# A change to a kernel

A Trainium2 kernel in Tile. Each change is traced through the code before it is run; then its result is given, and at the end why.

## The inputs

From the reference program:

~~~python
D_MODEL = 1024
BATCH = 1
SEQ = 256
DEPTH = 2
N_MIXERS = 2
N_POOL_LAYERS = (DEPTH + 1) // 2
N_DN_LAYERS = DEPTH // 2
RMS_EPS = 1e-6
POOL_WINDOWS = (2, 4, 8, 16)
POOL_GROUPS = len(POOL_WINDOWS)
POOL_GROUP_DIM = D_MODEL // POOL_GROUPS
DN_HEAD_DIM = 128
DN_HEADS = D_MODEL // DN_HEAD_DIM
DN_KEY_DIM = DN_HEADS * DN_HEAD_DIM
DN_CONV = 4
DN_CHUNK = 64
DN_IN_DIM = 4 * DN_KEY_DIM + 2 * DN_HEADS
DENSE_FF = 2816
N_EXPERTS = 8
TOP_K = 2
EXPERT_FF = 3584
DEPTH_2 = 1
MEM_LEN = 256
HD = 64
SB_HEADS = 8
FOX_HEADS = 8
MEM_HEADS = 4
MEM_HD = 128
D_SB = SB_HEADS * HD
D_FOX = FOX_HEADS * HD
D_MEM = MEM_HEADS * MEM_HD
N_BRANCH = 3
D_FF = 4 * D_MODEL
BLOCK_Q = 128
EPS = 1e-6
NEG_INF = -1e30
SPLITS = (D_SB, D_SB, D_SB, D_FOX, D_FOX, D_FOX, FOX_HEADS, D_MEM, N_BRANCH * D_MODEL)
D_IN = sum(SPLITS)
_drawn_inputs = setup_inputs
def setup_inputs(seed=0):
    out = dict(first_inputs(seed))
    for name, value in second_inputs(seed + 1).items():
        if name != "x":
            out[name + "_2"] = value
    return out
def setup_inputs(seed=0):
    import zlib
    import numpy as np
    out = dict(_drawn_inputs(seed))
    spreads = {}
    factors = {'g_mix_norm_2': 5.423,
     'g_mem_norm_2': 8.0,
     'g_fox_q_2': 8.0,
     'g_fox_k_2': 8.0,
     'g_mem_q_2': 8.0,
     'g_mem_k_2': 8.0,
     'g_mlp_norm_2': 9.36}
    for name, (base, spread) in spreads.items():
        noise = np.random.default_rng([zlib.crc32(name.encode()), seed]).standard_normal(out[name].shape)
        drawn = base * np.exp(spread * noise) if base else spread * noise
        out[name] = __import__('jax').numpy.asarray(drawn.astype(out[name].dtype))
    for name, factor in factors.items():
        out[name] = (out[name] * factor).astype(out[name].dtype)
    return out
~~~

## The kernel

This version passes the check below. Parts that the changes do not touch are left out, as marked.

~~~python
import math
from contextlib import ExitStack, contextmanager, nullcontext
import numpy as np
import concourse.bass as bass
import concourse.tile as tile
from concourse import mybir
from concourse._compat import with_exitstack
F32 = mybir.dt.float32
F32R = mybir.dt.float32r
BF16 = mybir.dt.bfloat16
I32 = mybir.dt.int32
AF = mybir.ActivationFunctionType
OP = mybir.AluOpType
AX = mybir.AxisListType
PSUM = bass.MemoryType.PSUM
D = 1024
NT = 256
KD = D // 128
FF0 = 2816
FF1 = 4096
NE = 8
FE = 3584
FFC = (1024, 1024, 1024, 512)
# ... lines 24 to 35 left out
def tblk(name, c0, k=KD, w=128):
    return (name, "t", c0, k, w)
def nrow(name, r0, c0, w, k=1):
    return (name, "n", r0, c0, w, k)
# ... lines 40 to 47 left out
def plan_first():
# ... lines 49 to 53 left out
    for c0 in (0, 512):
        u += [nrow("w_mem_kv_2", k, c0, 512, 2) for k in range(0, KD, 2)]
# ... lines 56 to 63 left out
def plan_moe():
    u, last = [], []
    for e in range(NE):
        f0 = 0
        for w in FFC:
# ... lines 69 to 74 left out
def plan_second():
    w = "w_in_2"
    u = [tblk(w, OFF_FL, KD, 8)]
    def nat(c0):
        return [nrow(w, j, c0, 512, 2) for j in range(0, KD, 2)]
# ... lines 80 to 88 left out
    for c0 in (OFF_FQ, OFF_FK, OFF_FV, OFF_MQ):
        u += nat(c0)
# ... lines 91 to 106 left out
def pack_tiles(units, cap, first=()):
    tiles, cur, n = [], [], 0
    for u in units:
        c = unit_cols(u)
        if n + c > (first[len(tiles)] if len(tiles) < len(first) else cap):
# ... lines 112 to 117 left out
def lay_unit(inp, u):
    w = inp[u[0]][0]
    kind = u[1]
    if kind == "t":
        _, _, c0, k, n = u
        return w[:k * 128, c0:c0 + n].reshape(k, 128, n).transpose(1, 0, 2).reshape(128, k * n)
    if kind == "n":
        _, _, r0, c0, n, k = u
        return w[r0 * 128:(r0 + k) * 128, c0:c0 + n].reshape(k, 128, n).transpose(1, 0, 2).reshape(128, k * n)
    if kind == "g":
        return w[u[2]].reshape(2, 128, 256).transpose(1, 0, 2).reshape(128, 512)
    _, _, e, r, c0, n = u
    return w[e, r * 128:(r + 1) * 128, c0:c0 + n]
def lay_stream(inp, units, cap, first=()):
    tiles = pack_tiles(units, cap, first)
    out = np.empty(128 * sum(n for _, n in tiles), np.float32)
# ... lines 134 to 143 left out
def const_cols():
    p = np.arange(128)[:, None]
    f = np.arange(128)[None, :]
    parts = {}
    parts["ident"] = (p == f)
# ... lines 149 to 151 left out
    parts["ones"] = np.ones((128, 128))
    parts["ones2"] = (p // 64 == f // 64)
    parts["negi"] = np.where(p <= f, 0.0, NEG)
    parts["negs"] = np.where(p < f, 0.0, NEG)
    parts["negc"] = np.where(p >= f, 0.0, NEG)
    parts["iota"] = f + 0 * p
    for s in (1, 2, 4, 8, 16, 32, 64):
        parts["lv%d" % s] = ((p // s) == (f // s) + 1) & ((p // (2 * s)) == (f // (2 * s)))
    parts["m1t"] = ((f // 1) == (p // 1) + 1) & ((p // 2) == (f // 2))
    parts["lt8"] = np.broadcast_to((np.arange(8)[None, :] < np.arange(8)[:, None]).reshape(1, 64), (128, 64))
    icnt = np.zeros((128, 8))
    for g, w in enumerate((2, 4, 8, 16)):
        for t in range(2):
            icnt[:, t * 4 + g] = 1.0 / np.minimum(np.arange(t * 128, t * 128 + 128) + 1, w)
    parts["icnt"] = icnt
    return {k: np.ascontiguousarray(v, dtype=np.float32) for k, v in parts.items()}
# ... lines 168 to 174 stand in the diff
    out = np.zeros((128, 4, 2, 256), np.float32)
    for g, w in enumerate((2, 4, 8, 16)):
        cnt = np.minimum(t + 1, w)
        for sc in range(2):
            d = t - (s + sc * 128)
            out[:, g, sc] = ((d >= 0) & (d < w)) * 1.0 - (d == 0) * cnt
    return out.reshape(128, 2048)
def small_cols(inp):
    parts = {}
# ... lines 184 to 187 left out
    parts["fqg"] = np.concatenate([fq, fq]).reshape(128, 1)
    parts["fkg"] = np.concatenate([fk, fk]).reshape(128, 1)
    parts["mqg"] = inp["g_mem_q_2"][0].reshape(128, 1)
    parts["mkg"] = inp["g_mem_k_2"][0].reshape(128, 1)
    parts["rw"] = inp["moe_router_w"][0].reshape(KD, 128, NE).transpose(1, 0, 2).reshape(128, KD * NE)
    for n, a in (("dtb", "dn_dt_bias"), ("alog", "dn_a_log"), ("rb", "moe_router_b"), ("bf", "b_forget_2")):
        parts[n] = np.broadcast_to(inp[a][0].reshape(1, 8), (128, 8))
# ... lines 195 to 197 left out
def lay_inputs(inputs):
    inp = {k: np.asarray(v) for k, v in inputs.items()}
    rows = np.stack([inp["norm_mix_g"][0], inp["norm_ffn_g"][0], inp["norm_mix_g"][1], inp["norm_ffn_g"][1],
# ... lines 201 to 203 left out
    return {
        "x": np.ascontiguousarray(inp["x"][0]),
        "mem": np.ascontiguousarray(inp["mem_2"][0]),
        "rows": np.ascontiguousarray(rows),
        "small": np.ascontiguousarray(np.concatenate([sm[n] for n, _ in SMALL_COLS], axis=1)),
        "cst": np.concatenate([v for v in const_cols().values()], axis=1),
        "band": band_const(),
        "slots": slot_const(),
# ... lines 212 to 216 left out
def cs(c):
    return slice(c * 128, (c + 1) * 128)
class Stream:
    def __init__(self, kb, units, src, cap, first=(), spare=()):
        self.kb, self.src, self.cap = kb, src, cap
        self.raw = None
        self.tiles = pack_tiles(units, cap, first)
# ... lines 224 to 258 left out
    def nxt(self, expect=None):
# ... lines 260 to 265 left out
        with self.kb.held():
            nc.scalar.copy(hi[:, :n], raw)
            eng.tensor_tensor(lo[:, :n], raw, hi[:, :n].bitcast(F32), op=OP.subtract)
        return hi, lo
class KB:
    def __init__(self, ctx, tc, I, out):
        self.ctx, self.tc, self.I, self.out = ctx, tc, I, out
# ... lines 273 to 275 left out
    def pool(self, name, bufs=1, **kw):
        return self.tc.tile_pool(name=name, bufs=bufs, reuse_waits="tile", **kw)
    def setup(self, wsp):
        nc, I = self.nc, self.I
# ... lines 280 to 287 left out
        x = I["x"].rearrange("(c p) d -> p c d", p=128)
# ... lines 289 to 294 left out
        nc.sync.dma_start(ct[:, :128], I["cst"][:, :128])
        self.C = {}
# ... lines 297 to 306 left out
        self.st = Stream(self, plan_first(), I["w_first"], RAW_D)
        self.stm = Stream(self, plan_moe(), I["w_moe"], RAW_M, FIRST_M)
        self.st2 = Stream(self, plan_second(), I["w_second"], RAW_D, spare=SPARE_2)
        def rest():
            nc.sync.dma_start(ct[:, 128:], I["cst"][:, 128:])
            nc.sync.dma_start(st, I["small"])
# ... lines 313 to 317 left out
    def row(self, i):
        g = self.gp.tile([128, D], F32, name="grow", bufs=2)
        r = self.I["rows"]
        self.nc.sync.dma_start(g, bass.AP(tensor=r.tensor, offset=r.offset + i * D, ap=[[0, 128], [1, D]]))
        return g
    def mm3(self, out, l, r, first, last):
        mm = self.nc.tensor.matmul
        mm(out, l[0], r[0], start=first, stop=False)
        mm(out, l[0], r[1], start=False, stop=False)
        mm(out, l[1], r[0], start=False, stop=last)
    def split_ps(self, hi, lo, ps):
        self.last_hi = self.nc.scalar.copy(hi, ps)
# ... lines 330 to 332 left out
    def first(self, ins, others):
# ... lines 334 to 352 left out
    def guess(self, y, x):
        self.nc.vector.tensor_scalar(y.bitcast(I32), x.bitcast(I32), -0.5, float(0x5F3759DF), op0=OP.mult, op1=OP.add)
    def rsqrt(self, x, pool, cols, name="rq"):
        V = self.nc.vector
# ... lines 357 to 365 left out
        V, pool = self.nc.vector, self.sp
# ... lines 367 to 380 left out
    def square(self, x, out, pool=None):
        j = pool.tile([128, 512], F32, name="junk2", bufs=2) if pool else self.gp.tile([128, 512], F32, name="junk")
        self.last_sq = self.nc.scalar.activation(j, x, AF.Square, scale=1.0 / 32, accum_out=out)
# ... lines 384 to 388 left out
        (self.r if r is None else r)[c] = self.rsqrt1(t, "r%d" % c)
    def norm_t(self, h, g, pool, ps, dst=None, name="xn", tname="xT", tag="pt", r=None, tpool=None, prio=1000,
# ... lines 391 to 397 left out
        for c in range(2):
            with self.soon(prio):
                for q in range(2):
                    sl = slice(q * 512, (q + 1) * 512)
                    self.last_xn = nc.vector.scalar_tensor_tensor(xn[:, c, sl], h[:, c, sl], r[c], g[:, sl],
                                                                  op0=OP.mult, op1=OP.mult)
                    if late and c == 0 and q == 1:
                        self.first(self.last_xn, late)
                    p = ps.tile([128, 4, 128], F32, name=tag)
                    for j in range(4):
                        nc.tensor.transpose(p[:, j], xn[:, c, (4 * q + j) * 128:(4 * q + j + 1) * 128], self.C["ident"])
                    if tight and c == 1 and q == 1:
                        self.first(self.last_xn, los)
# ... lines 411 to 420 left out
    def rows_acc(self, ws, xs, acc, first, last):
        for c in range(2):
            for i, (w, x) in enumerate(zip(ws, xs)):
                for n in range(2):
                    self.mm3(acc[c][n], (x[0][:, c * 128:(c + 1) * 128], x[1][:, c * 128:(c + 1) * 128]),
                             (w[0][:, n * 512:(n + 1) * 512], w[1][:, n * 512:(n + 1) * 512]),
                             first and i == 0, last and i == len(ws) - 1)
    def small_n(self, st, xT, name, n, pool, ps, tag="pt"):
# ... lines 429 to 431 left out
        for k in range(KD):
            ks = slice(k * n, (k + 1) * n)
            self.mm3(p[:n], (w[0][:, ks], w[1][:, ks]), (xT[0][:, k], xT[1][:, k]), k == 0, k == KD - 1)
        t = pool.tile([n, NT], F32, name="sm%d" % n)
        nc.scalar.copy(t, p[:n])
        p = ps.tile([128, 2, n], F32, name=tag)
        for c in range(2):
            nc.tensor.transpose(p[:, c], t[:, cs(c)], self.C["ident"][:n, :n])
        return p
    def lin_n(self, st, xT, acc, name, k=KD, group=4):
        for j in range(0, k, group):
            ws = [st.nxt(name) for _ in range(group)]
            xs = [(xT[0][:, j + i], xT[1][:, j + i]) for i in range(group)]
            self.rows_acc(ws, xs, acc, j == 0, j + group == k)
    def acc_tiles(self, ps):
        return [[ps.tile([128, 512], F32, name="acc%d%d" % (c, n)) for n in range(2)] for c in range(2)]
    def add_acc(self, acc):
        self.late = []
        for c in range(2):
            with self.soon(1000):
                for n in range(2):
                    s = self.h[:, c, n * 512:(n + 1) * 512]
                    ins = self.nc.vector.tensor_tensor(s, acc[c][n], s, op=OP.add)
# ... lines 455 to 457 left out
    def pool_layer(self, st):
        nc, tc, I = self.nc, self.tc, self.I
        with self.pool("pl", 1) as pl, self.pool("plps", 4, space=PSUM) as ps, \
                self.pool("placc", 1, space=PSUM) as pa:
            xn, xT = self.norm_t(self.h, self.g0, pl, ps)
            acc = self.acc_tiles(pa)
            self.lin_n(st, xT, acc, "pool_w_in")
            self.rest()
            band = pl.tile([128, 4, 2, NT], F32, name="band")
            nc.sync.dma_start(band, I["band"].rearrange("p (g s t) -> p g s t", g=4, s=2))
            bandr = pl.tile([128, 4, 2, NT], F32R, name="bandr")
            nc.scalar.copy(bandr, band)
            uh = pl.tile([128, 2, D], F32R, name="uh")
            ul = pl.tile([128, 2, D], F32R, name="ul")
            for c in range(2):
                for n in range(2):
                    s = slice(n * 512, (n + 1) * 512)
                    self.split_ps(uh[:, c, s], ul[:, c, s], acc[c][n])
            mh = pl.tile([128, KD, NT], F32R, name="mh", tag="xTh")
            ml = pl.tile([128, KD, NT], F32R, name="ml", tag="xTl")
            for b in range(0, KD, 2):
                p = ps.tile([128, 2, NT], F32, name="pt")
                for r in range(2):
                    ch = slice((b + r) * 128, (b + r + 1) * 128)
# ... lines 482 to 487 left out
            wg = [st.nxt("pool_w_group") for _ in range(4)]
            for c in range(2):
                for q in range(2):
                    p = ps.tile([128, 2, NT], F32, name="pt")
                    for r in range(2):
                        gi = 2 * q + r
                        for k in range(2):
                            self.mm3(p[:, r], (mh[:, 2 * gi + k, c * 128:(c + 1) * 128],
                                               ml[:, 2 * gi + k, c * 128:(c + 1) * 128]),
                                     (wg[gi][0][:, k * 256:(k + 1) * 256], wg[gi][1][:, k * 256:(k + 1) * 256]),
# ... lines 498 to 506 left out
    def ffn(self, st, row, pairs, up, down, gate=None, last=False, at=-1, extra=None):
        nc, tc = self.nc, self.tc
        with self.pool("ff", 1) as pl, self.pool("ffps", 4, space=PSUM) as ps, \
                self.pool("ffacc", 1, space=PSUM) as pa:
# ... lines 511 to 514 left out
            acc = self.acc_tiles(pa)
            prev = None
            def block(name):
                p = ps.tile([128, 2, NT], F32, name="pt")
# ... lines 519 to 521 left out
            for i in range(pairs + 1):
                cur = None
                if i == at:
                    with self.behind():
                        extra(ps)
                if i < pairs:
                    t = pl.tile([128, 2, NT], F32, name="hid", bufs=2)
                    if gate:
                        pg = block(gate)
                        nc.scalar.activation(t, pg, AF.Silu)
                        pu = block(up)
                        nc.vector.tensor_tensor(t, pu, t, op=OP.mult)
                    else:
                        pu = block(up)
# ... lines 536 to 541 left out
                if prev:
                    ws = [st.nxt(down) for _ in range(2)]
                    self.rows_acc(ws, [(prev[0][:, r], prev[1][:, r]) for r in range(2)], acc, i == 1, i == pairs)
                prev = cur
            if not last:
                self.add_acc(acc)
                return
            o = self.out.rearrange("(c p) d -> p c d", p=128)
            for c in range(2):
                for n in range(2):
                    sl = slice(n * 512, (n + 1) * 512)
                    nc.vector.tensor_tensor(self.h[:, c, sl], acc[c][n], self.h[:, c, sl], op=OP.add)
                    (nc.sync, nc.scalar)[n].dma_start(o[:, c, sl], self.h[:, c, sl])
    def deltanet(self, st):
        tc = self.tc
        with self.pool("dn", 1) as pl, self.pool("dnps", 2, space=PSUM) as pa, \
                self.pool("dnpm", 1, space=PSUM) as pm:
# ... lines 559 to 565 left out
    def dn_decay(self, st, xT, pl, pm):
        nc, C = self.nc, self.C
        mm = nc.tensor.matmul
        V = nc.vector
# ... lines 570 to 575 left out
        nc.scalar.activation(e, e, AF.Exp, scale=-1.0)
        V.tensor_scalar(e, e, 1.0, None, op0=OP.add)
# ... lines 578 to 586 left out
        nc.scalar.copy(gc, p)
# ... lines 588 to 594 left out
        V.tensor_tensor(ekd, p, gc, op=OP.subtract)
        nc.scalar.activation(ekd, ekd, AF.Exp)
        return beta, gd, gc, ngc, egc, ekd
    def dn_core(self, st, xT, dec, pl, wk, pa, pm):
        nc, C = self.nc, self.C
        mm = nc.tensor.matmul
        V = nc.vector
        beta, gd, gc, ngc, egc, ekd = dec
        def proj(part, hp):
            ps = pa.tile([128, 2, NT], F32, name="pt")
# ... lines 605 to 607 left out
        def conv(part, hp, y):
            ps = proj(part, hp)
            for r in range(2):
                blk = part * 8 + 2 * hp + r
                cw = C["conv"][:, blk * 4:blk * 4 + 4]
                nc.scalar.activation(y[:, r], ps[:, r], AF.Copy, scale=cw[:, 3:4])
# ... lines 614 to 617 left out
            nc.scalar.activation(y, y, AF.Silu)
        def normed(part, hp, y):
            p = pm.tile([128, 4, 128], F32, name="pn", bufs=2)
            for i, (r, c) in enumerate(CH):
                nc.tensor.transpose(p[:, i], y[:, r, cs(c)], C["ident"])
# ... lines 623 to 632 left out
            for i, (r, c) in enumerate(CH):
                nc.tensor.transpose(p[:, r, cs(c)], n[:, i], C["ident"])
            nc.scalar.copy(y, p)
            if part == 1:
                kd = wk.tile([128, 2, 128], F32, name="kdec", bufs=4)
                for r in range(2):
                    h = 2 * hp + r
                    nc.scalar.activation(kd[:, r], n[:, 2 * r], AF.Copy, scale=ekd[:, 0, h:h + 1])
# ... lines 641 to 665 left out
        for hp in range(4):
# ... lines 667 to 669 left out
            nc.scalar.activation(z, proj(3, hp), AF.Silu)
            outs.append((self.dn_out(hp, prep[hp], vT, wk, pm, beta, egc), z))
        oT = (pl.tile([128, KD, NT], F32R, name="oTh", tag="xTh"), pl.tile([128, KD, NT], F32R, name="oTl", tag="xTl"))
        acc = [[pm.tile([128, 512], F32, name="pn", bufs=2) for n in range(2)],
               [pm.tile([128, 512], F32, name="pm%d" % n) for n in range(2)]]
        for hp in range(4):
            o, z = outs[hp]
            p = pa.tile([128, 4, 128], F32, name="pt")
            for i in range(4):
                nc.tensor.transpose(p[:, i], o[:, i], C["ident"])
# ... lines 680 to 682 left out
            ws = [st.nxt("dn_w_out") for _ in range(2)]
            xs = [(oT[0][:, 2 * hp + i], oT[1][:, 2 * hp + i]) for i in range(2)]
            self.rows_acc(ws, xs, acc, hp == 0, hp == 3)
        self.add_acc(acc)
    def softplus(self, out, x, pool, shape):
        nc, V = self.nc, self.nc.vector
# ... lines 689 to 692 left out
        nc.scalar.activation(e, e, AF.Exp, scale=-1.0)
        V.tensor_scalar(u, e, 1.0, None, op0=OP.add)
        V.tensor_scalar(d, u, -1.0, None, op0=OP.add)
        V.tensor_tensor(d, e, d, op=OP.subtract)
        nc.scalar.activation(e, u, AF.Ln)
        V.reciprocal(u, u)
        V.tensor_tensor(d, d, u, op=OP.mult)
        V.tensor_tensor(e, e, d, op=OP.add)
        V.scalar_tensor_tensor(out, x, 0.0, e, op0=OP.max, op1=OP.add)
    def dn_solve(self, hp, qT, kT, wk, pm, beta, dt):
        nc, C = self.nc, self.C
        mm, V = nc.tensor.matmul, nc.vector
# ... lines 705 to 719 left out
        V.tensor_tensor(QK, p, dt, op=OP.mult)
# ... lines 721 to 723 left out
        V.tensor_tensor(W, b4(C["ident"]), W, op=OP.subtract)
        for s, Q in self.lev.items():
# ... lines 726 to 730 left out
            for i in range(4):
                nc.tensor.transpose(p[:, i], W[:, i], C["ident"])
            nc.scalar.copy(packed(T), even(p))
# ... lines 734 to 741 left out
            r = slice(0, Q.shape[2])
# ... lines 743 to 746 left out
    def dn_out(self, hp, prep, vT, wk, pm, beta, egc):
        nc, C = self.nc, self.C
        mm, V = nc.tensor.matmul, nc.vector
# ... lines 750 to 753 left out
        for i, (r, c) in enumerate(CH):
            nc.tensor.transpose(p[:, i], vT[:, r, cs(c)], C["ident"])
        v = wk.tile([128, 4, 128], F32, name="vnat", bufs=1)
        nc.scalar.copy(v, p)
# ... lines 758 to 761 left out
        for r in range(2):
            h = 2 * hp + r
            nc.scalar.activation(vn[:, 2 * r], p[:, r], AF.Copy, scale=beta[:, 0, h:h + 1])
# ... lines 765 to 767 left out
        S = wk.tile([128, 2, 128], F32, name="state")
        nc.scalar.copy(S, p[:, :2])
# ... lines 770 to 775 left out
        for r in range(2):
            h = 2 * hp + r
            nc.scalar.activation(qs[:, r], p[:, r], AF.Copy, scale=egc[:, 1, h:h + 1])
            nc.scalar.activation(qs[:, 2 + r], p[:, 2 + r], AF.Copy, scale=egc[:, 1, h:h + 1])
# ... lines 780 to 783 left out
        for r in range(2):
            h = 2 * hp + r
            nc.scalar.activation(vn[:, 2 * r + 1], p[:, r], AF.Copy, scale=beta[:, 1, h:h + 1])
# ... lines 787 to 790 left out
        for r in range(2):
            nc.scalar.copy(o[:, 2 * r], p[:, 2 * r])
# ... lines 793 to 801 left out
    def route(self, pl, rp, ps):
        nc, tc, C, V = self.nc, self.tc, self.C, self.nc.vector
        st = self.st
        mm = nc.tensor.matmul
        g = self.row(3)
        trisb = rp.tile([128, 128], BF16, name="trisb")
        onesb = rp.tile([128, 128], BF16, name="onesb")
        nc.gpsimd.tensor_copy(trisb, C["tris"])
        nc.gpsimd.tensor_copy(onesb, C["ones"])
# ... lines 811 to 819 stand in the diff
                sl = slice(q * 512, (q + 1) * 512)
                ins = V.tensor_tensor(hg[:, c, sl], self.h[:, c, sl], g[:, sl], op=OP.mult)
                if c == 0 and q == 1:
                    self.first(ins, self.late + [self.sts[0]])
                p = ps.tile([128, 4, 128], F32, name="pt")
                for j in range(4):
                    nc.tensor.transpose(p[:, j], hg[:, c, (4 * q + j) * 128:(4 * q + j + 1) * 128], C["ident"])
                copied = nc.scalar.copy(hT[:, 4 * q:4 * q + 4, cs(c)], p)
            if c == 0:
                self.first(copied, [self.sqs[1, 0], self.sqs[1, 1]])
# ... lines 830 to 833 left out
            p = ps.tile([128, NE], F32, name="pt")
            for k in range(KD):
                mm(p, hT[:, k, cs(c)], C["rw"][:, k * NE:(k + 1) * NE], start=k == 0, stop=k == KD - 1)
            V.scalar_tensor_tensor(lg[:, c], p, self.r[c], C["rb"], op0=OP.mult, op1=OP.add)
            V.tensor_scalar(self.hn[:, c], hg[:, c], self.r[c], None, op0=OP.mult)
        rank = rp.tile([128, 2, NE], F32, name="rank")
        gt = rp.tile([128, 2, NE, NE], F32, name="gt")
        eq = rp.tile([128, 2, NE, NE], F32, name="eq")
        lb = lg[:, :, None, :].to_broadcast([128, 2, NE, NE])
        l1 = lg[:, :, :, None].to_broadcast([128, 2, NE, NE])
        V.tensor_tensor(gt, lb, l1, op=OP.is_gt)
        V.tensor_tensor(eq, lb, l1, op=OP.is_equal)
        V.tensor_tensor(eq, eq, C["lt8"].rearrange("p (a b) -> p a b", a=NE)[:, None].to_broadcast([128, 2, NE, NE]),
                        op=OP.mult)
        V.tensor_tensor(gt, gt, eq, op=OP.add)
        V.tensor_reduce(rank, gt, axis=AX.X, op=OP.add)
        self.sel = pl.tile([128, 2, NE], F32, name="sel")
        selb = rp.tile([128, 2, NE], BF16, name="selb")
        V.tensor_scalar(selb, rank, 2.0, None, op0=OP.is_lt)
        p = ps.tile([128, 3, NE], F32, name="pt")
# ... lines 854 to 858 left out
        self.pos = pl.tile([128, 3, NE], F32, name="pos")
        V.tensor_copy(self.pos, p)
        V.tensor_scalar(self.sel, rank, 2.0, None, op0=OP.is_lt)
        m = rp.tile([128, 2], F32, name="mx")
        V.tensor_reduce(m, lg, axis=AX.X, op=OP.max)
        V.tensor_tensor(lg, lg, m[:, :, None].to_broadcast([128, 2, NE]), op=OP.subtract)
        nc.scalar.activation(lg, lg, AF.Exp)
        self.gates = pl.tile([128, 2, NE], F32, name="gates")
        self.weigh = lg, pl.tile([128, 2], F32, name="sg")
    def gate(self):
        V = self.nc.vector
        lg, m = self.weigh
        V.tensor_tensor(lg, lg, self.sel, op=OP.mult)
        V.tensor_reduce(m, lg, axis=AX.X, op=OP.add)
        V.reciprocal(m, m)
        V.tensor_tensor(self.gates, lg, m[:, :, None].to_broadcast([128, 2, NE]), op=OP.mult)
    def mem_norm(self, rp, ps):
        nc = self.nc
        mem = rp.tile([128, 2, D], F32, name="mem")
        m = self.I["mem"].rearrange("(c p) d -> p c d", p=128)
# ... lines 879 to 884 left out
    def memory(self, st, pa, pm):
        nc, C = self.nc, self.C
        acc = [pm.tile([128, 512], F32, name="pn", bufs=2) for _ in range(2)]
        self.heads(self.nat512(st, self.mT, "w_mem_kv_2", acc), 4, C["mkg"], self.mk, self.rp, pa)
        acc = [pm.tile([128, 512], F32, name="pm%d" % i) for i in range(2)]
        for c, p in enumerate(self.nat512(st, self.mT, "w_mem_kv_2", acc)):
            nc.scalar.copy(self.mv[:, c], p)
    def gather(self, e, wk, pt):
        nc, C, V = self.nc, self.C, self.nc.vector
        mm = nc.tensor.matmul
        oh = wk.tile([128, 2, 128], F32, name="oh")
        for c in range(2):
            ins = V.tensor_scalar(oh[:, c], C["iota"], self.pos[:, c, e:e + 1], self.sel[:, c, e:e + 1],
# ... lines 898 to 900 left out
                self.gate()
        xg = wk.tile([128, KD, 128], F32, name="xg")
        for q in range(2):
            p = pt.tile([128, 4, 128], F32, name="pt")
            for j in range(4):
                for c in range(2):
                    mm(p[:, j], self.hn[:, c, (4 * q + j) * 128:(4 * q + j + 1) * 128], oh[:, c],
                       start=c == 0, stop=c == 1)
            nc.scalar.copy(xg[:, 4 * q:4 * q + 4], p)
# ... lines 910 to 942 stand in the diff
        st = self.stm
        self.pins[2] = 0
# ... lines 945 to 990 stand in the diff
                main(p, xg, wg, w // 2)
                hid = wk.tile([128, 512], F32, name="hid")
                nc.scalar.activation(hid[:, :w // 2], p[:, :w // 2], AF.Silu)
                wu = [st.plain("moe_w_up") for _ in range(KD)]
# ... lines 995 to 1007 stand in the diff
                    lists[e + 1] = self.gather(e + 1, wk, pt)
            if prev:
                e0, c0, hT, hTx = prev
                if c0 == 0:
                    acc[e0] = pd.tile([128, 512], F32, name="dacc")
                wd = [st.plain("moe_w_down") for _ in range(FFC[c0] // 128)]
                for f, wf in enumerate(wd):
                    s, j = divmod(f, len(wd) // 2)
                    for n in range(2):
                        mm(acc[e0][n * 64:(n + 1) * 64], hT[:, j, s * 64:(s + 1) * 64], wf[:, n * 512:(n + 1) * 512],
                           start=c0 == 0 and f == 0, stop=c0 == len(FFC) - 1 and f == len(wd) - 1)
            if i < len(chunks):
                p = pt.tile([128, 4, 128], F32, name="pt")
                for j in range(w // 256):
# ... lines 1022 to 1051 stand in the diff
                if e0 == 4:
                    self.rare(pg, pt, pd)
            prev = cur
    def block2(self, st):
        nc, V = self.nc, self.nc.vector
        with self.pool("b2", 1) as pl, ExitStack() as first:
            px = first.enter_context(self.pool("b2x", 1))
            with self.pool("b2ps", 3, space=PSUM) as pa, self.pool("b2pm", 1, space=PSUM) as pm:
                xT, finish = self.entry(px, pl, pa)
                lf, nF = self.forget(st, xT, pl, pm)
                q, k, v = self.qkv(pl)
                for b in range(4):
                    p = self.pair_t(st, xT, "w_in_2", pa)
                    nc.scalar.activation(q[:, b], p[:, 0], AF.Copy, scale=0.125)
                    nc.scalar.copy(k[:, b], p[:, 1])
# ... lines 1067 to 1069 left out
                first.close()
# ... lines 1071 to 1075 left out
    def nat(self, st, xT, pa, t):
        acc = [pa.tile([128, 512], F32, name="pt") for _ in range(2)]
        for c, p in enumerate(self.nat512(st, xT, "w_in_2", acc)):
            self.nc.scalar.copy(t[:, c], p)
        return [t[:, c] for c in range(2)]
    def entry(self, px, pl, ps):
        nc, V = self.nc, self.nc.vector
# ... lines 1083 to 1087 left out
        def scale(eng, c, q):
# ... lines 1089 to 1091 left out
        for c in range(2):
            scale(nc.gpsimd, c, 0)
            square(0, c, 0)
        self.first(scale(V, 0, 1), self.late)
        scale(V, 1, 1)
# ... lines 1097 to 1116 left out
        p = pa.tile([128, 2, NT], F32, name="pt")
# ... lines 1118 to 1120 left out
    def nat512(self, st, xT, name, acc):
        for k in range(0, KD, 2):
            w = st.nxt(name)
            for c in range(2):
                cs = slice(c * 128, (c + 1) * 128)
                for r in range(2):
                    self.mm3(acc[c], (xT[0][:, k + r, cs], xT[1][:, k + r, cs]),
                             (w[0][:, r * 512:(r + 1) * 512], w[1][:, r * 512:(r + 1) * 512]),
                             k + r == 0, k + r == KD - 1)
        return acc
    def heads(self, ps2, n, gain, out, wk, ps, tag="pt", bufs=None):
        nc, V = self.nc, self.nc.vector
        w = 512 // n
        for c in range(2):
# ... lines 1135 to 1137 left out
            V.tensor_reduce(s, sq.rearrange("p (h d) -> p h d", h=n), axis=AX.X, op=OP.add)
# ... lines 1139 to 1143 left out
            for j in range(4):
                nc.tensor.transpose(p[:, j], sq[:, j * 128:(j + 1) * 128], self.C["ident"])
            nc.scalar.activation(out[:, :, cs(c)], p, AF.Copy, scale=gain)
    def forget(self, st, xT, pl, pm):
        nc, C, V = self.nc, self.C, self.nc.vector
        mm = nc.tensor.matmul
# ... lines 1150 to 1160 left out
        nc.scalar.copy(nF, p)
        return lf, nF
    def mix(self, st, xT, first, lf, nF, pl, wk, pa, pm):
        nc, C, V = self.nc, self.C, self.nc.vector
# ... lines 1165 to 1182 left out
        q, k, v = first
# ... lines 1184 to 1196 left out
        self.heads(nat(pl.tile([128, 2, 512], F32, name="mqn", tag="v2", bufs=2)), 4, C["mqg"], mq, wk, pm, tag="pr", bufs=2)
# ... lines 1198 to 1204 left out
        acc = [[pm.tile([128, 512], F32, name="pz", bufs=2) for n in range(2)],
               [pm.tile([128, 512], F32, name="pr", bufs=2) for n in range(2)]]
        for g in range(2):
# ... lines 1208 to 1210 left out
            ws = [st.nxt("w_out_2") for _ in range(4)]
            self.rows_acc(ws, [(t[0][:, i], t[1][:, i]) for i in range(4)], acc, g == 0, g == 1)
        self.add_acc(acc)
    def put_o(self, o, hb, po, wk):
        self.split_ps(o[0][:, hb], o[1][:, hb], po)
    def stick(self, hb, q, k, v, o, wk, pm):
        nc, C, V = self.nc, self.C, self.nc.vector
        mm = nc.tensor.matmul
        po = pm.tile([128, NT], F32, name="po")
        for r in range(2):
            ps = slice(r * 64, (r + 1) * 64)
# ... lines 1222 to 1225 left out
            nc.scalar.copy(z, pz)
            e = wk.tile([128, 384], F32, name="sbe", tag="e2")
            nc.scalar.activation(e, z, AF.Abs)
            nc.scalar.activation(e, e, AF.Exp, scale=-1.0)
# ... lines 1230 to 1246 left out
    def fox(self, hb, q, k, v, lf, nF, o, wk, pm):
        nc, C, V = self.nc, self.C, self.nc.vector
        mm = nc.tensor.matmul
        po = pm.tile([128, NT], F32, name="po")
        for r in range(2):
            h = 2 * hb + r
            ps = slice(r * 64, (r + 1) * 64)
# ... lines 1254 to 1262 left out
            nc.scalar.copy(fr[:, 128:256], pf[:, 0:128])
# ... lines 1264 to 1272 left out
            for c, s in enumerate((slice(0, 128), slice(128, 384))):
                V.tensor_reduce(m[:, c:c + 1], z[:, s], axis=AX.X, op=OP.max, negate=True)
                nc.scalar.activation(z[:, s], z[:, s], AF.Exp, bias=m[:, c:c + 1], accum_out=l[:, c:c + 1])
            V.reciprocal(l, l)
            for c, s in enumerate((slice(0, 128), slice(128, 384))):
                V.tensor_scalar(z[:, s], z[:, s], l[:, c:c + 1], None, op0=OP.mult)
            for j in range(3):
                nc.tensor.transpose(pT[:, j * 128:(j + 1) * 128], z[:, j * 128:(j + 1) * 128], C["ident"])
            pt = wk.tile([128, 384], F32, name="fxp", tag="s2")
            nc.scalar.copy(pt, pT)
# ... lines 1283 to 1285 left out
    def mematt(self, hh, mq, mk, mv, o, wk, pm):
        nc, C, V = self.nc, self.C, self.nc.vector
        mm = nc.tensor.matmul
# ... lines 1289 to 1294 left out
        V.tensor_reduce(m, pz, axis=AX.X, op=OP.max)
        V.tensor_scalar(m, m, -sc, None, op0=OP.mult)
        z = wk.tile([128, 2, NT], F32, name="mmz", tag="z2")
        for c in range(2):
            nc.scalar.activation(z[:, c], pz[:, c], AF.Exp, bias=m[:, c:c + 1], scale=sc, accum_out=l[:, c:c + 1])
# ... lines 1300 to 1303 left out
        for c in range(2):
            for s in range(2):
                nc.tensor.transpose(pT[:, s, c * 128:(c + 1) * 128], z[:, c, s * 128:(s + 1) * 128], C["ident"])
        pt = wk.tile([128, 2, NT], F32, name="mmp", tag="s2")
        nc.scalar.copy(pt, pT)
        po = pm.tile([128, NT], F32, name="po")
        for s in range(2):
            mm(po, mv[:, s, hh * 128:(hh + 1) * 128], pt[:, s], start=s == 0, stop=s == 1)
        self.put_o(o, hh, po, wk)
    def rare(self, pg, pt, pd):
        t = self.stm.where[self.stm.i][0]
# ... lines 1315 to 1323 stand in the diff
        index = {u: i for i, u in enumerate(sm.units)}
        def unit(u):
            t, c = sm.where[index[u]]
            n, w = sm.tiles[t][1], unit_cols(u)
            r = rs[sum(used) % 3]
            used.append(1)
            nc.sync.dma_start(r[:, :w], bass.AP(tensor=sm.src.tensor, offset=sm.src.offset + sm.offs[t] * 128 + c,
                                                ap=[[n, 128], [1, w]]))
            return r
        room = [sm.raw.tile([128, RAW_M], F32, name="raw") for _ in range(2)]
        misc, xg, hid, hT, y, *rs = [t[:, i:i + 1024] for t in room for i in range(0, RAW_M, 1024)]
        used = []
# ... lines 1336 to 1342 stand in the diff
                                op0=OP.is_equal, op1=OP.mult)
            for q in range(2):
                p = pt.tile([128, 512], F32, name="pt")
                for j in range(4):
                    for c in range(2):
                        mm(p[:, j * 128:(j + 1) * 128], self.hn[:, c, (4 * q + j) * 128:(4 * q + j + 1) * 128],
                           oh[:, c], start=c == 0, stop=c == 1)
                nc.scalar.copy(xg[:, q * 512:(q + 1) * 512], p)
            p = pt.tile([128, 260], F32, name="pt")
            for c in range(2):
                nc.tensor.transpose(p[:, c * 128:(c + 1) * 128], oh[:, c], C["ident"])
# ... lines 1354 to 1360 stand in the diff
                for part, name in enumerate(("moe_w_gate", "moe_w_up")):
                    p = [pg.tile([128, 512], F32, name=n) for n in ("pg", "pu")]
                    for k in range(KD):
                        w = unit((name, "e", e, k, f0, fw))
                        for s in halves:
                            mm(p[s], xg[:, k * 128:(k + 1) * 128], w[:, s * 512:(s + 1) * 512],
                               start=k == 0, stop=k == KD - 1)
                    for s in halves:
                        hs = hid[:, s * 512:(s + 1) * 512]
                        if part == 0:
                            nc.scalar.activation(hs, p[s], AF.Silu)
                        else:
                            V.tensor_tensor(hs, p[s], hs, op=OP.mult)
                for s in halves:
                    p = pt.tile([128, 512], F32, name="pt")
                    for j in range(4):
                        nc.tensor.transpose(p[:, j * 128:(j + 1) * 128], hid[:, (4 * s + j) * 128:(4 * s + j + 1) * 128],
                                            C["ident"])
                    nc.scalar.copy(hT[:, s * 512:(s + 1) * 512], p)
                for k in range(fw // 128):
                    w = unit(("moe_w_down", "e", e, f0 // 128 + k, 0, D))
                    for s in range(2):
                        mm(acc[s], hT[:, k * 128:(k + 1) * 128], w[:, s * 512:(s + 1) * 512],
                           start=f0 == 0 and k == 0, stop=f0 + fw == FE and k == fw // 128 - 1)
                f0 += fw
            for s in range(2):
                ys = y[:, s * 512:(s + 1) * 512]
                nc.scalar.activation(ys, acc[s], AF.Copy, scale=oht[:, 256:257])
                for t in range(2):
                    p = pt.tile([128, 512], F32, name="pt")
# ... lines 1391 to 1394 left out
def build(ctx, tc, I, out):
    kb = KB(ctx, tc, I, out)
# ... lines 1397 to 1401 left out
    with kb.pool("mkv") as mkp:
# ... lines 1403 to 1406 left out
        kb.ffn(kb.st, 1, 11, "ffn_w_up", "ffn_w_down", gate="ffn_w_gate", at=6,
               extra=lambda ps: kb.mem_norm(rp, ps))
        kb.deltanet(kb.st)
        with kb.pool("moe") as pl:
            with kb.pool("rt") as rp, kb.pool("rtps", 4, space=PSUM) as ps:
# ... lines 1412 to 1436 left out
~~~

## The check

Each version is built for the chip and then run in the instruction-level simulator with its race detector on. The run must end, and the outputs must be finite and agree with the reference within bounds. A version can fail by a data race, a semaphore race, a deadlock, NaN or inf, wrong values, a read of memory that it has not written, or a refusal by the build. The simulator fills memory that was never written with NaN and refuses most reads of bytes that still belong to an earlier tile. Tile gives a tile its slot at its first write; tiles of one tag take their slots in the order in which the code first writes them, while other ready work may be reordered; a deadlock over slots is found when the kernel is built.

## Change 1, to the kernel above

~~~diff
--- before.py
+++ after.py
@@ -168,7 +168,7 @@
 def slot_const():
     f = np.broadcast_to(np.arange(128), (128, 128))
     quad = np.arange(128)[:, None] // 32 == np.arange(4)
-    return np.concatenate([f % 64, 64 + f % 32, 96 + f % 32, quad], axis=1).astype(np.float32)
+    return np.concatenate([f % 64, 64 + f % 32, quad], axis=1).astype(np.float32)
 def band_const():
     s = np.arange(128)[:, None]
     t = np.arange(256)[None, :]
@@ -811,9 +811,9 @@
         hT = rp.tile([128, KD, NT], F32, name="hgT")
         hg = rp.tile([128, 2, D], F32, name="hg")
         self.hn = pl.tile([128, 2, D], F32, name="hn")
-        slots = pl.tile([128, 388], F32, name="slots")
+        slots = pl.tile([128, 260], F32, name="slots")
         nc.sync.dma_start(slots, self.I["slots"])
-        C["iotas"], C["quad"] = slots[:, :384], slots[:, 384:]
+        C["iotas"], C["quad"] = slots[:, :256], slots[:, 256:]
         lg = pl.tile([128, 2, NE], F32, name="lg")
         for c in range(2):
             for q in range(2):
@@ -910,33 +910,26 @@
         return xg
     def spread(self, e, wk, pt):
         nc, C, V = self.nc, self.C, self.nc.vector
-        og = wk.tile([128, 2, 384], F32, name="og", bufs=1)
+        og = wk.tile([128, 2, 256], F32, name="og", bufs=1)
         for c in range(2):
             V.tensor_scalar(og[:, c], C["iotas"], self.pos[:, c, e:e + 1], self.gates[:, c, e:e + 1],
                             op0=OP.is_equal, op1=OP.mult)
-        p = pt.tile([128, 2, 128], F32, name="pt")
-        for t in range(2):
-            nc.tensor.transpose(p[:, t], og[:, t, 0:128], C["ident"])
-        first = wk.tile([128, 2, 128], F32, name="og1")
-        nc.scalar.copy(first, p)
         p = pt.tile([128, 2, 2, 128], F32, name="pt")
         for r in range(2):
             for t in range(2):
-                nc.tensor.transpose(p[:, r, t], og[:, t, (r + 1) * 128:(r + 2) * 128], C["ident"])
-        more = wk.tile([128, 4, 2, 2, 128], F32, name="og2", bufs=1)
+                nc.tensor.transpose(p[:, r, t], og[:, t, r * 128:(r + 1) * 128], C["ident"])
+        first = wk.tile([128, 2, 128], F32, name="og1")
+        nc.scalar.copy(first, p[:, 0])
+        more = wk.tile([128, 4, 2, 128], F32, name="og2")
         for n in range(4):
-            nc.scalar.activation(more[:, n], p, AF.Copy, scale=C["quad"][:, n:n + 1])
+            nc.scalar.activation(more[:, n], p[:, 1], AF.Copy, scale=C["quad"][:, n:n + 1])
         return first, more
     def experts(self, raws):
-        with self.pool("mogu", 1, space=PSUM) as pg, self.pool("most", 2, space=PSUM) as pt, \
+        with self.pool("mogu", 1, space=PSUM) as pg, self.pool("most", 3, space=PSUM) as pt, \
                 self.pool("mody", 1, space=PSUM) as pd:
             with self.pool("mow", 2) as wk:
                 self.expert_loop(wk, pg, pt, pd)
             raws.close()
-    def lists(self, rounds, run):
-        for r in range(2):
-            with self.tc.If(rounds > r):
-                run(r)
     def expert_loop(self, wk, pg, pt, pd):
         nc, C, V = self.nc, self.C, self.nc.vector
         mm = nc.tensor.matmul
@@ -945,46 +938,43 @@
         lists, spreads = {0: self.gather(0, wk, pt)}, {}
         cnt = wk.tile([128, 1], F32, name="cntf", bufs=1)
         self.cnti = wk.tile([128, 1], I32, name="cnti", bufs=1)
-        more = wk.tile([128, NE], F32, name="more", bufs=1)
-        rnd = wk.tile([128, NE], I32, name="rounds", bufs=1)
-        V.tensor_scalar(more, self.pos[:, 2], 64.0, None, op0=OP.is_gt)
-        V.scalar_tensor_tensor(more, self.pos[:, 2], 96.0, more, op0=OP.is_gt, op1=OP.add)
-        V.tensor_copy(rnd, more)
+        counts = wk.tile([128, NE], I32, name="counts", bufs=1)
+        V.tensor_copy(counts, self.pos[:, 2])
         V.tensor_reduce(cnt, self.pos[:, 2], axis=AX.X, op=OP.max)
         V.tensor_copy(self.cnti, cnt)
-        gx, ux = [pg.tile([128, 2, 256], F32, name=n) for n in ("gx", "ux")]
-        dx = self.dx = pd.tile([128, 2, 256], F32, name="dx")
-        for t in (gx, ux, dx):
+        gx = pg.tile([128, 2, 256], F32, name="gx")
+        self.dx = pd.tile([128, 512], F32, name="dx")
+        dx = self.dx[:, :256]
+        for t in (gx, self.dx):
             V.memset(t, 0.0)
         chunks = [(e, c) for e in range(NE) for c in range(len(FFC))]
         acc = {}
-        rounds = {}
+        count = {}
         prev = None
         def main(p, xg, ws, w):
             for k in range(KD):
                 for s in range(2):
                     mm(p[s * 64:(s + 1) * 64, :w], xg[:, k, 0:64], ws[k][:, s * w:(s + 1) * w],
                        start=k == 0, stop=k == KD - 1)
-        def extra(p, r, xg, ws, w):
+        def extra(r, xg, ws, w):
             for k in range(KD):
                 for q in range(4):
-                    mm(p[q * 32:(q + 1) * 32, r, :w], xg[:, k, 64 + 32 * r:96 + 32 * r], ws[k][:, q * w:(q + 1) * w],
+                    mm(gx[q * 32:(q + 1) * 32, r, :w], xg[:, k, 64:96], ws[k][:, q * w:(q + 1) * w],
                        start=k == 0, stop=k == KD - 1, skip_group_check=True)
-        def extra_down(r, hTx, ws, c):
+        def extra_down(hTx, ws, c):
             n = len(ws) // 4
             for f, w in enumerate(ws):
                 g, j = divmod(f, n)
                 for q in range(4):
-                    mm(dx[q * 32:(q + 1) * 32, r], hTx[:, r, j, g * 32:(g + 1) * 32], w[:, q * 256:(q + 1) * 256],
-                       start=r == 0 and c == 0 and f == 0, stop=c == len(FFC) - 1 and f == len(ws) - 1,
-                       skip_group_check=True)
+                    mm(dx[q * 32:(q + 1) * 32], hTx[:, j, g * 32:(g + 1) * 32], w[:, q * 256:(q + 1) * 256],
+                       start=c == 0 and f == 0, stop=c == len(FFC) - 1 and f == len(ws) - 1, skip_group_check=True)
         for i in range(len(chunks) + 1):
             cur = None
             if i < len(chunks):
                 e, c = chunks[i]
                 w = FFC[c]
                 if c == 0:
-                    rounds[e] = nc.values_load(rnd[0:1, e:e + 1], engines=(mybir.EngineType.PE,), min_val=0, max_val=2)
+                    count[e] = nc.values_load(counts[0:1, e:e + 1], engines=(mybir.EngineType.PE,), min_val=0, max_val=NT)
                 xg = lists[e]
                 wg = [st.plain("moe_w_gate") for _ in range(KD)]
                 p = pg.tile([128, 512], F32, name="pg")
@@ -995,13 +985,12 @@
                 p = pg.tile([128, 512], F32, name="pu")
                 main(p, xg, wu, w // 2)
                 V.tensor_tensor(hid[:, :w // 2], p[:, :w // 2], hid[:, :w // 2], op=OP.mult)
-                def up(r):
-                    extra(gx, r, xg, wg, w // 4)
-                    extra(ux, r, xg, wu, w // 4)
-                self.lists(rounds[e], up)
-                hidx = wk.tile([128, 2, 256], F32, name="hidx")
-                nc.scalar.activation(hidx[:, :, :w // 4], gx[:, :, :w // 4], AF.Silu)
-                V.tensor_tensor(hidx[:, :, :w // 4], ux[:, :, :w // 4], hidx[:, :, :w // 4], op=OP.mult)
+                with self.tc.If(count[e] > 64):
+                    extra(0, xg, wg, w // 4)
+                    extra(1, xg, wu, w // 4)
+                hidx = wk.tile([128, 256], F32, name="hidx")
+                nc.scalar.activation(hidx[:, :w // 4], gx[:, 0, :w // 4], AF.Silu)
+                V.tensor_tensor(hidx[:, :w // 4], gx[:, 1, :w // 4], hidx[:, :w // 4], op=OP.mult)
                 if c == 1:
                     spreads[e] = self.spread(e, wk, pt)
                 if c == 2 and e + 1 < NE:
@@ -1022,30 +1011,28 @@
                     nc.tensor.transpose(p[:, j], hid[:, j * 128:(j + 1) * 128], C["ident"])
                 cur_hT = wk.tile([128, 4, 128], F32, name="hT")
                 nc.scalar.copy(cur_hT[:, :w // 256], p[:, :w // 256])
-                p = pt.tile([128, 2, 2, 128], F32, name="pt")
-                for r in range(2):
-                    for j in range(w // 512):
-                        nc.tensor.transpose(p[:, r, j], hidx[:, r, j * 128:(j + 1) * 128], C["ident"])
-                cur_hTx = wk.tile([128, 2, 2, 128], F32, name="hTx")
-                V.tensor_copy(cur_hTx[:, :, :w // 512], p[:, :, :w // 512])
+                p = pt.tile([128, 2, 128], F32, name="pt")
+                for j in range(w // 512):
+                    nc.tensor.transpose(p[:, j], hidx[:, j * 128:(j + 1) * 128], C["ident"])
+                cur_hTx = wk.tile([128, 2, 128], F32, name="hTx")
+                V.tensor_copy(cur_hTx[:, :w // 512], p[:, :w // 512])
                 cur = (e, c, cur_hT, cur_hTx)
             if prev:
-                self.lists(rounds[e0], lambda r: extra_down(r, hTx, wd, c0))
+                with self.tc.If(count[e0] > 64):
+                    extra_down(hTx, wd, c0)
             if prev and c0 == len(FFC) - 1:
-                first, more2 = spreads.pop(e0)
+                first, more = spreads.pop(e0)
                 y = wk.tile([128, 512], F32, name="y", bufs=1)
                 nc.scalar.copy(y, acc.pop(e0))
-                yx = wk.tile([128, 2, 256], F32, name="yx", bufs=1)
+                yx = wk.tile([128, 256], F32, name="yx", bufs=1)
                 V.tensor_copy(yx, dx)
                 for t in range(2):
                     ps = [pt.tile([128, 512], F32, name="pt") for _ in range(2)]
                     for n in range(2):
                         mm(ps[n], first[n * 64:(n + 1) * 64, t], y[n * 64:(n + 1) * 64], start=True, stop=True)
-                    def add(r):
-                        for n in range(4):
-                            mm(ps[n // 2][:, (n % 2) * 256:(n % 2 + 1) * 256], more2[:, n, r, t], yx[:, r],
-                               start=False, stop=True, skip_group_check=True)
-                    self.lists(rounds[e0], add)
+                    for n in range(4):
+                        mm(ps[n // 2][:, (n % 2) * 256:(n % 2 + 1) * 256], more[:, n, t], yx,
+                           start=False, stop=True, skip_group_check=True)
                     for n in range(2):
                         hs = self.h[:, t, n * 512:(n + 1) * 512]
                         self.late = [V.tensor_tensor(hs, ps[n], hs, op=OP.add)]
@@ -1315,9 +1302,10 @@
         while self.stm.next_load < min(t + RAWS_M - 2, len(self.stm.tiles)):
             self.stm.load()
         most = self.nc.values_load(self.cnti[0:1, 0:1], min_val=0, max_val=NT)
-        with self.tc.If(most > 128):
-            self.overflow(pg, pt, pd)
-    def overflow(self, pg, pt, pd):
+        for first in (96, 224):
+            with self.tc.If(most > first):
+                self.overflow(first, pg, pt, pd)
+    def overflow(self, first, pg, pt, pd):
         nc, C, V = self.nc, self.C, self.nc.vector
         mm = nc.tensor.matmul
         sm = self.stm
@@ -1336,7 +1324,7 @@
         pos = misc[:, 0:2 * NE].rearrange("p (c e) -> p c e", c=2)
         oh = misc[:, 128:384].rearrange("p (c t) -> p c t", c=2)
         oht = misc[:, 512:769]
-        V.tensor_scalar(pos, self.pos[:, 0:2], -128.0, None, op0=OP.add)
+        V.tensor_scalar(pos, self.pos[:, 0:2], -float(first), None, op0=OP.add)
         for e in range(NE):
             for c in range(2):
                 V.tensor_scalar(oh[:, c], C["iota"], pos[:, c, e:e + 1], self.sel[:, c, e:e + 1],
@@ -1354,7 +1342,7 @@
             for c in range(2):
                 mm(p[:, 256:257], oh[:, c], self.gates[:, c, e:e + 1], start=c == 0, stop=c == 1)
             nc.scalar.copy(oht, p[:, :257])
-            acc = [pd.tile([128, 512], F32, name="dacc"), self.dx.rearrange("p r d -> p (r d)")]
+            acc = [pd.tile([128, 512], F32, name="dacc"), self.dx]
             f0 = 0
             for fw in FFC:
                 halves = range(fw // 512)
~~~

### Trace

1. Hunks in order.
 - `slot_const`: the constant goes from 388 to 260 columns.
 - `route`: tile `slots` becomes [128, 260]; `C["iotas"]` is columns 0:256 and `C["quad"]` is 256:260.
 - `spread`: `og` is [128,2,256], there is one `pt` tile instead of two, and `more` is [128,4,2,128] with the pool's two buffers.
 - `experts`: `most` goes from 2 to 3 PSUM buffers; method `lists` is removed.
 - `expert_loop` head: `counts` replaces `more` and `rnd`; `ux` goes, and `gx` holds gate in half 0 and up in half 1; `self.dx` is [128,512] and `dx` its first half; `extra` and `extra_down` lose the second round.
 - Loop body: `If(count[e] > 64)`, smaller `hidx`, `hTx` and `yx`; the addition of `more` by `yx` becomes unconditional.
 - `rare` and `overflow`: two conditional calls with `first` = 96 and 224; `acc[1]` is `self.dx`.

2. Constant and slices. The host builds `[f % 64, 64 + f % 32, quad]`, which is 128 + 128 + 4 = 260, equal to the tile width. `slots[:, :256]` gives values 0..63 twice, then 64..95 four times; `slots[:, 256:]` is the four quadrant masks. The declaration of the DRAM input is in left-out lines; the printed `"slots": slot_const()` passes the array itself. The shapes agree.

3. PSUM banks. Pool `mogu` holds `pg`, `pu`, `gx`, 3 banks; `most` holds 3; `mody` holds `dacc` and `dx`, 2. The sum is 8, which is all there is. The largest `pt` tile, [128,2,2,128] fp32, is 2048 bytes, one bank. `gx` is 2·256·4 = 2048 bytes and `self.dx` 512·4 = 2048. SBUF: `og2` is 4096 bytes times 2 buffers against 8192 times 1, equal; `og`, `hidx`, `hTx` and `yx` shrink, and `counts` replaces two tiles. No growth in the pool.

4. Does one bank for gate and up spoil accumulation? `extra(0, ...)` runs k = 0..7 with q = 0..3 inside, and only then does `extra(1, ...)` begin. At k=0 of `extra(1)` each quadrant's `start` clears the bits of the entire bank on that quadrant. The Trainium skill's PSUM page says the bits are cleared and not the data, and that trouble comes from two groups open at once. Group 0 made its last add at k=7, and the four q writes lie in different quadrants. Half 0 keeps its sums. For k=1 of `extra(1)` the bits of half 1's columns were set at k=0, so it adds. Closed by the call order `extra(0, ...)`, `extra(1, ...)`.

5. Do two engines now meet in the `gx` bank? ScalarE reads `gx[:, 0]` into `hidx`; VectorE reads `gx[:, 1]` with `hidx` as its other input, so it follows ScalarE through `hidx`. The next chunk's PE writes go to the same tile and Tile orders them after both readers. The VectorE operation has one PSUM input, `gx[:, 1]`, since `hidx` is in SBUF. Legal and ordered.

6. Initial contents. When `count[e] <= 64` the `If` is skipped and `gx` is read anyway. `for t in (gx, self.dx): V.memset(t, 0.0)` fills both whole tiles before the loop, so the first read gives Silu(0)·0 = 0. Later skipped chunks read finite leftovers of an earlier expert. Those become `hTx`, which `extra_down` uses only under the same `count[e0] > 64`.

7. Down sums. For c0=0, 8 weight rows give n=2; f=0 has g=0, j=0, f=7 has g=3, j=1; weight row f covers hidden columns g·256 + j·128, the same as quadrant g, block j of `hidx`. For the last chunk w=512, n=1, g=f, j=0, and one block of 128 is transposed. `start` is true only at c=0, f=0, once for each q, each a separate quadrant; later matmuls add. At f=0 no quadrant of an open `dx` group is cleared by another, because `dx[:, 256:]` has no user in the main path. Closed.

8. The unconditional addition. For an expert with at most 64 tokens, `yx` is stale. Can it reach `ps`? `og` is `(iotas == pos) * gates`. Selected tokens then have positions below 64 and never equal 64..95; unselected ones have gates made by `lg * sel`, zero. So `more` is all zero, and zero times a finite `yx` adds zero. `dx` is finite: memset, expert sums, or what `overflow` leaves. No NaN source.

9. Accumulation in `ps`. For each t the two K=64 matmuls write `ps[0]` and `ps[1]` over all 512 columns and 128 partitions with `start=True`, setting the bits. The four `more` matmuls use `start=False` and add at n=0: ps[0] 0:256, n=1: ps[0] 256:512, n=2 and 3: ps[1]. Row-tile question: `first[0:64]` goes to `ps[0]`, `first[64:128]` to `ps[1]`, and then a K=128 matmul writes `ps[0]`. The collision the skill's PSUM page describes is between different row tiles in flight; a 128-row matmul occupies the row groups of both earlier ones, and matmuls start and complete in program order. The same pair of kinds stood in the old `add`, with a branch between them; its absence changes no operand. Block mapping: `more[:, n, t]` keeps partitions 32n..32n+31, where `dx` holds output columns 256n onward. Correct.

10. `spread`. The four transposes fill `p[:, r, t]`; `first` copies `p[:, 0]` and `more[:, n]` scales `p[:, 1]`, both on ScalarE, shapes [128,2,128]. `first` holds slots 0..63 twice, as `first[n * 64:(n + 1) * 64, t]` wants. The local name `more` in the loop is now only the tuple from `spreads.pop`; the old `more` tile is gone with its readers.

11. Slots of `pt`. The most held at once is the pair `ps` in each t; with 3 buffers the next t can take one free and one released after its `tensor_tensor`. The transposes of `hid` and `hidx` each release after one copy. No cycle.

12. Counts. `V.tensor_copy(counts, self.pos[:, 2])` writes fp32 counts as int32 before any `values_load`. The load at c==0 serves chunks 0..3 and the trailing iteration: at i=32, e0=7 and `count[7]` exists. All code under these conditions is PE work, and the load names PE.

13. Coverage. Main takes positions 0..63, extra 64..95; `gather` fills 128 columns, but only 0:64 and 64:96 are read, so 96..127 is not counted twice. `overflow(96)` matches iota 0..127 to positions 96..223, and `overflow(224)` takes 224..255; NT = 256 bounds positions to 255. Gaps: none.

14. Two overflows in a row and deadlock. Each takes two `raw` tiles; `rare` stops its loading loop at `t + RAWS_M - 2`, leaving two slots. The second call's `room` can take the slots the first call's tiles give up after their last use in the first `If`. Its `pg`, `pu`, `dacc` and `pt` tiles follow the first call's uses likewise. Can `dx` be open then? The call stands under `e0 == 4`, after `yx` is copied in the code, and the next expert's `extra_down` comes in the next iteration. `acc[1]` is [128,512], fitting `mm(acc[s], ...)` with 512 columns. `used` and `rs` are local to each call. Part of `overflow` and `Stream.load` is left out.

15. Weighing. No fault was found. The riskiest new access is the unconditional `more` by `yx` product on a stale `dx`; the memset of `self.dx` and the zero gates in `og` close it. Next is the second `overflow` taking `raw` slots, closed by the release of the first pair. The forecast is that the version passes.

Verdict before the run: it passes the check (chance of passing: 87 in 100).

### Result

The version passed the check. It also gave the right result on a Trainium2 chip.

## Why change 1 passed

A near version failed with a data race:

~~~text
PsumBankConflict: PSUM bank conflict (core 0): PE WRITE(pt_6138) and the earlier PE WRITE(pt_6138) both use PSUM bank 3, partitions 0-31, and nothing orders them: the earlier instruction is PE instruction #3368 and engine PE is only synchronized with PE instructions through #3365. PSUM collision: two Tensor Engine matmuls from different row tiles (stationary operands at SBUF partitions 0 and 32, tiling mode 32x128) write the same PSUM bank quadrant (partitions 0-127 and 0-127) without ordering. The PE array runs different row tiles of one tiling mode concurrently; on trn2 this is NRT error 1004 (PSUM_COLLISION) at 4 or more fp32 columns per matmul and silently wrong sums at 1-2 columns.
[cut]
~~~

From that version to this one:

~~~diff
--- before.py
+++ after.py
@@ -168,5 +168,6 @@
 def slot_const():
     f = np.broadcast_to(np.arange(128), (128, 128))
-    return np.concatenate([f % 64, 64 + f % 32], axis=1).astype(np.float32)
+    quad = np.arange(128)[:, None] // 32 == np.arange(4)
+    return np.concatenate([f % 64, 64 + f % 32, quad], axis=1).astype(np.float32)
 def band_const():
     s = np.arange(128)[:, None]
@@ -811,6 +812,7 @@
         hg = rp.tile([128, 2, D], F32, name="hg")
         self.hn = pl.tile([128, 2, D], F32, name="hn")
-        C["iotas"] = pl.tile([128, 256], F32, name="slots")
-        nc.sync.dma_start(C["iotas"], self.I["slots"])
+        slots = pl.tile([128, 260], F32, name="slots")
+        nc.sync.dma_start(slots, self.I["slots"])
+        C["iotas"], C["quad"] = slots[:, :256], slots[:, 256:]
         lg = pl.tile([128, 2, NE], F32, name="lg")
         for c in range(2):
@@ -917,7 +919,10 @@
             for t in range(2):
                 nc.tensor.transpose(p[:, r, t], og[:, t, r * 128:(r + 1) * 128], C["ident"])
-        slots = wk.tile([128, 2, 2, 128], F32, name="ogs")
-        nc.scalar.copy(slots, p)
-        return slots[:, 0], slots[:, 1]
+        first = wk.tile([128, 2, 128], F32, name="og1")
+        nc.scalar.copy(first, p[:, 0])
+        more = wk.tile([128, 4, 2, 128], F32, name="og2")
+        for n in range(4):
+            nc.scalar.activation(more[:, n], p[:, 1], AF.Copy, scale=C["quad"][:, n:n + 1])
+        return first, more
     def experts(self, raws):
         with self.pool("mogu", 1, space=PSUM) as pg, self.pool("most", 3, space=PSUM) as pt, \
@@ -1027,6 +1032,5 @@
                         mm(ps[n], first[n * 64:(n + 1) * 64, t], y[n * 64:(n + 1) * 64], start=True, stop=True)
                     for n in range(4):
-                        q = slice(n * 32, (n + 1) * 32)
-                        mm(ps[n // 2][:, (n % 2) * 256:(n % 2 + 1) * 256], more[q, t], yx[q],
+                        mm(ps[n // 2][:, (n % 2) * 256:(n % 2 + 1) * 256], more[:, n, t], yx,
                            start=False, stop=True, skip_group_check=True)
                     for n in range(2):
~~~

The place that could most easily break is the slot add, where four `more` matmuls write two PSUM tiles: n=0 and n=1 share `ps[0]` in columns 0:256 and 256:512, and n=2 and n=3 share `ps[1]`.

The near version took `more[q, t], yx[q]`, with `q` a 32-partition slice. Each matmul then ran as its own row tile, at partitions 0, 32, 64 and 96. The message names one tile, pt_6138, and stationary operands at partitions 0 and 32 in mode 32x128. Of the four, n=0 and n=1 start at partitions 0 and 32 and share `ps[0]`, so they are the pair; disjoint columns of one bank do not help. The rule is in the message and in the Trainium skill's PSUM page: different row tiles of one tiling mode must not write one bank quadrant unordered.

Here `more[:, n, t], yx` contracts all 128 partitions, so all four use the whole row range and no two row tiles run side by side. `scale=C["quad"][:, n:n + 1]` zeroes the partitions outside quadrant n, so the product still sums only output block n. The `quad` columns in `slot_const` and the 260-wide `slots` supply that mask.

The two K=64 matmuls are different row tiles, but n=0 writes `ps[0]` and n=1 writes `ps[1]`, separate banks.

The trace in hindsight. The forecast was right. Step 9 decided it: it raised the row-tile question, put the two 64-row tiles in separate banks and noted that the later matmuls have K=128. It did not compare the four `more` matmuls with one another, and step 15 ranked the stale `yx` product above this bank hazard. 

The pass settles step 9's K=64 then K=128 order into `ps[0]` for the checker, and the chip gave the right result. Step 2 left the input declaration unseen, and step 14 rested partly on left-out lines of `overflow` and `Stream.load`; the pass closes step 2 as to building and running, and step 14 as to building. Whether the run's counts entered either overflow call is not shown.

To carry over. Where matmuls add into different columns of one PSUM bank, check the start partition and height of each stationary operand. On trn2, 32-row slices at different partitions are different row tiles and collide when, in one tiling mode, they write one bank quadrant unordered, while full 128-partition operands with zeroed quadrants do not.
